# A change to a kernel

A Trainium2 kernel in raw Bass. Each change is traced through the code before it is run; then its result is given, and at the end why.

## The inputs

From the reference program:

~~~python
D_MODEL = 1024
BATCH = 1
SEQ = 512
DEPTH = 2
D_BRANCH = 512
M_HEADS = 4
M_HEAD_DIM = D_BRANCH // M_HEADS
M_CHUNK = 64
M_CONV = 4
R_BLOCKS = 8
R_BLOCK_DIM = D_BRANCH // R_BLOCKS
R_CONV = 4
R_C = 8.0
A_HEADS = 8
A_HEAD_DIM = D_BRANCH // A_HEADS
IDX_HEADS = 8
IDX_DIM = 64
TOPK_MAX = 256
Q_BLOCK = 128
ROPE_THETA = 10000.0
D_FF = 3 * D_MODEL
FFN_CONV = 3
EPS = 1e-6
IN_SPLITS = (
    2 * D_BRANCH,
    D_BRANCH,
    D_BRANCH,
    M_HEADS,
    M_HEADS,
    D_BRANCH,
    D_BRANCH,
    D_BRANCH,
    D_BRANCH,
    D_BRANCH,
    IDX_HEADS * IDX_DIM,
    IDX_DIM,
    IDX_HEADS,
    3 * D_MODEL,
)
N_IN = sum(IN_SPLITS)
CHUNK = 64
D_RWKV = D_MODEL // 2
HEAD_SIZE = 64
N_HEADS = D_RWKV // HEAD_SIZE
D_DECAY_LORA = max(32, int(round(1.8 * D_MODEL ** 0.5 / 32)) * 32)
D_AAA_LORA = max(32, int(round(1.8 * D_MODEL ** 0.5 / 32)) * 32)
D_MV_LORA = max(32, int(round(0.7 * D_MODEL ** 0.5 / 32)) * 32)
D_POOL = D_MODEL // 2
N_MOD = 6 * D_MODEL
def setup_inputs(seed=0):
    out = dict(first_inputs(seed))
    for name, value in second_inputs(seed + 1).items():
        if name != "x":
            out[name + "_2"] = value
    return out
def setup_inputs(seed=0):
    import zlib
    import numpy as np
    out = dict(_drawn_inputs(seed))
    spreads = {}
    factors = {'mlstm_conv_b': 5.5,
     'mlstm_i_bias': 64.0,
     'mlstm_norm': 5.305,
     'rglru_b_a': 44.713,
     'rglru_b_x': 23.775,
     'ffn_conv_b': 3.239,
     'norm_final': 2.729,
     'v_down_2': 2.987,
     'mu_v_2': 7.021,
     'w_up_2': 8.0,
     'a0_2': 8.0,
     'v0_2': 64.0,
     'v_up_2': 2.956,
     'k_k_2': 15.22,
     'k_a_2': 4.192,
     'lnx_g_2': 10.987,
     'lnx_b_2': 60.595,
     'pool_scale_2': 9.388,
     'norm_ffn': 4.118,
     'norm2_g_2': 3.491}
    for name, (base, spread) in spreads.items():
        noise = np.random.default_rng([zlib.crc32(name.encode()), seed]).standard_normal(out[name].shape)
        drawn = base * np.exp(spread * noise) if base else spread * noise
        out[name] = __import__('jax').numpy.asarray(drawn.astype(out[name].dtype))
    for name, factor in factors.items():
        out[name] = (out[name] * factor).astype(out[name].dtype)
    return out
~~~

## The kernel

This version passes the check below. Parts that the changes do not touch are left out, as marked.

~~~python
import math
from collections import namedtuple
from contextlib import ExitStack, contextmanager
import numpy as np
import concourse.bass as bass
from concourse import mybir
FP32 = mybir.dt.float32
FP32R = mybir.dt.float32r
ALU = mybir.AluOpType
ACT = mybir.ActivationFunctionType
AX = mybir.AxisListType
P = 128
D = 1024
S = 512
DEPTH = 2
KD = D // P
ST = S // P
# ... lines 18 to 31 left out
CH = 64
NCH = S // CH
NP = 4
# ... lines 35 to 43 left out
    cols = {}
# ... lines 45 to 71 left out
class Core:
# ... lines 73 to 79 left out
    def sem(self, name):
        if name not in self.sems:
            if name not in self.idle and self.made < self.MOST:
                self.idle[name] = self.ctx.enter_context(self.nc.semaphore(name))
                self.made += 1
            self.sems[name] = self.idle.pop(name if name in self.idle else next(iter(self.idle)))
        if name not in self.used and not name.startswith(self.LASTING):
            self.used.append(name)
        return self.sems[name]
    @contextmanager
    def stage(self):
# ... lines 91 to 93 left out
        first = [n for n in nums if n - 1 not in nums]
        last = [n for n in nums if n + 1 not in nums]
# ... lines 96 to 108 left out
        self.core = core
# ... lines 110 to 177 left out
        after = self.sections[at + len(names):at + len(names) + 1] if more else []
# ... lines 179 to 193 left out
class Kernel:
    SQ, NTMP, RSTD, ROWS = 17, 12, 14, 27
    def __init__(self, tag, other=None, nc=None, ctx=None, const_dram=None):
# ... lines 197 to 204 left out
        self.core = core = Core(nc, ctx)
# ... lines 206 to 210 left out
        self.cols = core.sb("param_cols", [P, 2, P])
        self.small = core.sb("small", [P, 300])
        flat = core.sb("arena", [P, 52 * S + 16])
        self.arena = flat[:, 0:52 * S].rearrange("p (a n) -> p a n", n=S)
# ... lines 215 to 218 left out
        self.ps = ctx.enter_context(nc.psum_tensor("banks", [P, 8, S], FP32))
# ... lines 220 to 226 left out
    def c(self, name):
        a, b = CONST_COLS[name]
        return self.const[:, a:b]
    def col(self, name, j=0):
# ... lines 231 to 238 left out
    def params(self, bank=5):
        nc, core, ps = self.nc, self.core, self.ps
        zero, came, turned, cols_ok = (core.sem(self.tag + "rows_zero"), core.sem(self.tag + "param_in"),
# ... lines 242 to 258 left out
        def dve_part(dve):
            dve.wait_ge(turned, 1)
# ... lines 261 to 308 left out
        sem = self.core.sem
# ... lines 310 to 323 left out
    def six_dve(self, dve, n, j):
        def add(to, other):
            self.nc.vector.tensor_tensor(self.sq(to), self.sq(to), self.sq(other), ALU.add).then_inc(n.pair, 1)
# ... lines 327 to 337 left out
    def sum_columns(self, pe, n, sq, cols, first, last):
# ... lines 339 to 341 left out
        for t in range(ST):
            ins = self.nc.tensor.matmul(self.ps[:, 4 + t, 0:w], sq[:, t * P:t * P + P], cols,
# ... lines 344 to 347 left out
    def spread_pe(self, pe, n, rstd, bank, wait=True):
        if wait:
            pe.wait_ge(n.rstd, 1)
        for t in range(ST):
            ins = self.nc.tensor.matmul(self.ps[:, bank, t * P:t * P + P], rstd[:, t:t + 1].to_broadcast([P, P]),
                                        self.c("ident"), start=True, stop=True)
        ins.then_inc(n.spread, 1)
# ... lines 355 to 433 left out
    def merge(self, srcs, gate, acc_at, prod_at, out, first_bank=None, last_gates=None):
        nc, core, ring, ps, A = self.nc, self.core, self.ring, self.ps, self.arena
        u = self.u0["branch"]
        sem = core.sem
# ... lines 438 to 444 left out
        def act_part(act):
            for b in range(n_br):
# ... lines 447 to 449 left out
                if b or not first_made:
                    nc.scalar.activation(dst, self.tiles(srcs[b], 4), ACT.Copy).then_inc(y_hi, 1)
# ... lines 452 to 486 left out
        def dve_part(dve):
            def lo_of(b):
                dve.wait_ge(y_hi, b + 1 - first_made)
                hl = slice(4 * (b % 2), 4 * (b % 2) + 4)
                nc.vector.tensor_tensor(self.lo[:, hl, :], self.tiles(srcs[b], 4),
                                        self.hi[:, hl, :].bitcast(FP32), ALU.subtract).then_inc(y_lo, 1)
# ... lines 493 to 526 left out
class Outer:
    def __init__(self, k, tag, name, pairs, source, base=0, gate=None, first=2, cut=False):
        self.cut, self.tag = cut, tag
        self.k, self.pairs, self.source, self.base, self.gate, self.first = k, pairs, source, base, gate, first
# ... lines 531 to 545 left out
    def hi(self, act, i, s):
        self.k.nc.scalar.activation(self.k.hi[:, self.at(i, s), :], self.source(i, s), ACT.Copy).then_inc(self.hi_ok, 1)
    def lo(self, dve, i, s):
        k = self.k
        dve.wait_ge(self.hi_ok, i * 2 + (s + 1))
        k.nc.vector.tensor_tensor(k.lo[:, self.at(i, s), :], self.source(i, s), k.hi[:, self.at(i, s), :].bitcast(FP32),
                                  ALU.subtract).then_inc(self.lo_ok, 1)
    def slot_pe(self, pe, i, s, first):
# ... lines 554 to 559 left out
        for kk in range(width):
            op = self.base + 2 * s + kk
            for m in range(KD):
# ... lines 563 to 565 left out
                ins = three_pass(k.nc, k.ps[:, m, :], (wh[:, kk, cols], wl[:, kk, cols]),
                                 (k.hi[:, op, :], k.lo[:, op, :]), first and kk == 0, False)
                if kk == 0 and m == 0:
                    ins.then_inc(ring.tile[s], 1)
                elif kk == width - 1 and m == KD - 1:
                    ins.then_inc(ring.done[s], 1)
    def last_pe(self, pe, between):
# ... lines 573 to 577 left out
        for n, m in enumerate(self.order):
            cols = slice(m * P, m * P + P)
            for kk in (0, 1):
                op = self.base + 2 * s + kk
                ins = three_pass(k.nc, k.ps[:, m, :], (wh[:, kk, cols], wl[:, kk, cols]),
                                 (k.hi[:, op, :], k.lo[:, op, :]), False, kk == 1)
                if n == 0 and kk == 0:
                    ins.then_inc(ring.tile[s], 1)
                elif n == KD - 1 and kk == 1:
                    ins.then_inc(ring.done[s], 1)
                elif kk == 1:
                    ins.then_inc(self.tile_ok, 1)
            between(n)
    def early(self):
        last = self.pairs - 1
# ... lines 593 to 691 left out
    def norm_twice(self, nxt):
        k, n, last_u = self.k, self.n, self.u0 + self.pairs
        ps, nc = k.ps, k.nc
# ... lines 695 to 735 left out
        def final_x(dve):
            dve.wait_ge(n.spread, 2)
            for m in range(KD):
                g = nxt.col("first_gain", m)
                ins = nc.vector.scalar_tensor_tensor(k.x[:, m, :], k.x[:, m, :], g, ps[:, 5, :], ALU.mult, ALU.mult)
            ins.then_inc(k.core.sem("x_final"), 1)
# ... lines 742 to 744 left out
class First(Kernel):
    AQ, AK, AV, QI, KI, SC, YB, T = 0, 4, 8, 12, 16, 17, 21, 25
# ... lines 747 to 819 left out
    def top_rounds(self, dve, qt, r0, r1):
        A, w, best = self.arena, (qt + 1) * P, self.small[:, 0:8]
        total = A[:, self.SC + qt, 0:w]
        left = A[:, self.SC, 2 * P:2 * P + w] if qt == 1 else A[:, self.AV + 2, 0:w]
# ... lines 824 to 831 left out
    def branch_inputs(self, n, rope_dram, small_dram, before, after=None, raw=None):
        nc, core, ring, ps, A = self.nc, self.core, self.ring, self.ps, self.arena
        u, sem, pad = self.u0, core.sem, self.pad
        i_bias, f_bias, w_a, w_x = small_dram
        cos, sin = A[:, 46, :], A[:, 47, :]
        turned = [A[:, self.T, :], A[:, self.T + 1, :]]
# ... lines 838 to 853 left out
        LT = [A[:, self.QI + 1 + i, :] for i in range(3)]
# ... lines 855 to 859 left out
        table_in, turn_ok, turn_used = sem("table_in"), sem("turned"), sem("turned_used")
# ... lines 861 to 1043 left out
        def rope_act(act, i, u_, b):
            self.wait_tile(act, u_, b)
            act.wait_ge(turn_used, i)
            for q in range(4):
                ins = nc.scalar.activation(turned[b % 2][32 * q:32 * q + 32, :],
                                           ps[32 * swapped(q):32 * swapped(q) + 32, b, :], ACT.Copy)
            ins.then_inc(turn_ok, 1)
# ... lines 1051 to 1059 left out
        def pad_act(act, i, u_, b):
# ... lines 1061 to 1063 left out
            nc.scalar.activation(pad[b % 2][:, 3:3 + S], ps[:, b, :], ACT.Copy).then_inc(ring.bank_free[b], 1)
# ... lines 1065 to 1074 left out
        def lru_gates_act(act, j):
# ... lines 1076 to 1080 left out
            for m, name in ((0, "lru_ba"), (1, "lru_bx")):
                for q in (0, 1):
                    r = slice(64 * q, 64 * q + 64)
                    ins = nc.scalar.activation(LT[m][r, :], ps[64 * m:64 * m + 64, 4 + q, :], ACT.Sigmoid,
                                               bias=self.col(name, j)[r, :])
                ins.then_inc(rl_ok, 1)
# ... lines 1087 to 1096 left out
        def act_part(act):
# ... lines 1098 to 1100 left out
            for q in range(4):
                ins = nc.scalar.activation(turned[1][32 * q:32 * q + 32, :],
                                           ps[32 * swapped(q):32 * swapped(q) + 32, 1, :], ACT.Copy)
            ins.then_inc(turn_ok, 1)
# ... lines 1105 to 1147 left out
            for b in range(4):
                self.wait_tile(act, u["mv"], 3)
                nc.scalar.activation(self.values[:, b, :, 0:P], ps[:, b, :].rearrange("p (h d) -> p h d", h=4),
                                     ACT.Copy).then_inc(ring.bank_free[b], 1)
# ... lines 1152 to 1195 left out
            for h in (0, 1):
# ... lines 1197 to 1201 left out
                nc.scalar.activation(A[:, self.YA + h, :], ps[:, turn_bank[h], :], ACT.Copy,
                                     scale=self.col("mlstm_norm", h)).then_inc(yt_used, 1)
            for b in range(4):
                self.wait_tile(act, u["av"], 3)
                nc.scalar.activation(A[:, self.AV + b, :], ps[:, b, :], ACT.Copy).then_inc(ring.bank_free[b], 1)
        tt_, ts_, stt_ = nc.vector.tensor_tensor, nc.vector.tensor_scalar, nc.vector.scalar_tensor_tensor
        def rope_dve(dve, i, dst, b):
# ... lines 1209 to 1212 left out
            tt_(dst, dst, turned[b % 2], ALU.add).then_inc(turn_used, 1)
# ... lines 1214 to 1253 left out
        def conv_dve(dve, i, b, w, j, dst, taps, jw):
# ... lines 1255 to 1257 left out
            for t in range(1, taps):
                dve.drain()
                ins = stt_(dst, src[:, t:t + S], self.col(w + "_w", jw + t * self.conv_tiles[w]), dst,
                           ALU.mult, ALU.add)
            ins.then_inc(conv_ok, 1)
        def gap_dve(dve, h):
# ... lines 1264 to 1266 left out
            for j in range(ST):
                e = prob[:, off[j]:off[j] + S - j * P]
                ts_(e, ps[:, 7, j * P:S], am[:, j, h:h + 1], 0.0, ALU.subtract, ALU.max).then_inc(gap, 1)
# ... lines 1270 to 1278 left out
        def value_dve(dve, h):
            head = lambda v: v[:, 4 * h:4 * h + 4]
            blocks = lambda v: v.rearrange("p (t d) -> p t d", t=ST)
            wide = lambda v: head(v).unsqueeze(2).to_broadcast([P, ST, P])
# ... lines 1283 to 1294 left out
            tt_(y, value_at[:, :, 0:P], wide(rcp), ALU.mult).then_inc(pv_used, 1)
# ... lines 1296 to 1300 left out
            tt_(y, y, wide(stat), ALU.add).then_inc(cent, 1)
# ... lines 1302 to 1468 left out
    def gates_attention(self):
        nc, core, ring, ps, A = self.nc, self.core, self.ring, self.ps, self.arena
        u = self.u0["gates"]
        sem = core.sem
        att, biased, negmax, p_sum, p_t, pt_ok, pt_used, y_ps, y_ok, yt, yt_ok = (
            sem("att"), sem("att_biased"), sem("neg_max"), sem("probs"), sem("probs_t"), sem("probs_t_ok"),
            sem("pv_done"), sem("y_ps"), sem("y_tm"), sem("y_t"), sem("y_t_used"))
# ... lines 1476 to 1479 left out
        SC = 64 ** -0.5
# ... lines 1481 to 1568 left out
        def att_act(act, n0):
            qt = order[n0]
            n = (qt + 1) * P
            for h in range(A_HEADS):
# ... lines 1573 to 1579 left out
                nc.scalar.activation(prob_t[c % 2][:, 0:n], ps[:, 5, 0:n], ACT.Copy).then_inc(pt_ok, 1)
# ... lines 1581 to 1619 left out
        def att_dve(dve, n0):
# ... lines 1621 to 1640 left out
            nc.vector.tensor_tensor(A[:, self.SC + qt, :].rearrange("p (h d) -> p h d", h=A_HEADS),
                                    ps[:, 6, :].rearrange("p (h d) -> p h d", h=A_HEADS),
                                    tot.unsqueeze(2).to_broadcast([P, A_HEADS, 64]), ALU.mult).then_inc(y_ok, 1)
# ... lines 1644 to 1674 left out
    def ffn_up(self, n, ada, mod_at, params, down):
        adav = ada.rearrange("(k p) n -> p k n", p=P)
        ada_w, acc, turned = self.tiles(0, KD), self.arena[:, 20, :], self.arena[:, 9, :]
# ... lines 1678 to 1682 left out
        nc, core, ring, ps, A = self.nc, self.core, self.ring, self.ps, self.arena
        u = self.u0["up"]
        sem = core.sem
# ... lines 1686 to 1691 left out
        LAST = 11
# ... lines 1693 to 1700 left out
                        last = nc.tensor.matmul(ps[32 * r:32 * r + 32, 4, 0:48], self.c("ident2")[:, 32 * g:32 * g + 32],
                                                columns[:, r, :], start=(g == 0), stop=(g == 1))
# ... lines 1703 to 1708 left out
        def act_part(act):
            act.wait_ge(pad_zero, 1)
            def turn(i):
                act.wait_ge(ada_used, i + 1)
                act.dma_start(ada_w, adav[:, :, bass.ds(i * 512, 512)]).then_inc(ada_in, 16)
                for t in (0, 1):
                    self.wait_tile(act, i + u, t)
                    nc.scalar.activation(pad[t][:, 3:3 + S], ps[:, t, :], ACT.Copy)\
                        .then_inc(ring.bank_free[t], 1)
                    act.drain().then_inc(pad_ok, 1)
                self.schedule.hi(act, i + (u + 1), 0)
                for t in (0, 1):
                    act.wait_ge(conv_ok, i * 2 + (t + 1))
                    nc.scalar.activation(g[t], g[t], ACT.Gelu_apprx_tanh).then_inc(gelu_ok, 1)
# ... lines 1723 to 1730 left out
        def dve_part(dve):
# ... lines 1732 to 1734 left out
            def conv(i):
                for t in (0, 1):
# ... lines 1737 to 1741 left out
                    for k in (1, 2):
                        dve.drain()
                        ins = nc.vector.scalar_tensor_tensor(g[t], pad[t][:, 1 + k:1 + k + S], w[k], g[t],
                                                             ALU.mult, ALU.add)
                    ins.then_inc(conv_ok, 1)
            def condition(i):
                dve.wait_ge(ada_in, i * 16 + 16)
                nc.vector.tensor_scalar(acc, ada_w[:, 0, :], c_act[:, 0:1], None, ALU.mult)
                for k in range(1, KD):
                    dve.drain()
                    ins = nc.vector.scalar_tensor_tensor(acc, ada_w[:, k, :], c_act[:, k:k + 1], acc,
                                                         ALU.mult, ALU.add)
                ins.then_inc(ada_used, 1)
# ... lines 1755 to 1772 left out
            condition(LAST).then_inc(mod_sums, 1)
# ... lines 1774 to 1784 left out
        def bank_ready(pe, m):
            if m < 4:
                pe.wait_ge(ring.bank_free[m], u + LAST + 1)
# ... lines 1788 to 1794 left out
        A = self.arena
# ... lines 1796 to 1852 left out
class Second(Kernel):
    R, K, V, B, KK, G, GG, YB = 0, 4, 8, 12, 16, 20, 24, 28
# ... lines 1855 to 1857 left out
    KB_TM, V_TM, BB_TM = 40, 32, 44
# ... lines 1859 to 1874 left out
    def sections(self, w_in, v_down, proj_a, proj_b, w_out, gu, down):
# ... lines 1876 to 1880 left out
        def columns(v, first, other=SLOT, step=512):
# ... lines 1882 to 1894 left out
        half = lambda b: b[:, 0:1024]
# ... lines 1896 to 1927 left out
    def inputs(self, n, pool_w, lora_w, x_final, final_x=None):
        nc, core, ring, ps, A = self.nc, self.core, self.ring, self.ps, self.arena
        u = self.u0
        sem = core.sem
# ... lines 1932 to 1934 left out
        wide = A[:, 42:44, :].rearrange("p a n -> p (a n)")[:, 0:S + 16]
# ... lines 1936 to 1941 left out
        W = 16
        mu_buf, mu_row, _ = self.param_at["mu"]
        def shift_act(act, n, u_, b):
            self.wait_tile(act, u_, b)
            act.wait_ge(shift_ok, n)
            nc.scalar.activation(pad[b % 2][:, W:W + S], ps[:, b, :], ACT.Copy).then_inc(ring.bank_free[b], 1)
# ... lines 1948 to 1955 left out
        def pool_out(act, g):
            act.wait_ge(pool_prod, g + 1)
            nc.scalar.activation(A[:, self.YB + g, :], ps[:, 4 + g, :], ACT.Copy,
                                 scale=self.col("pool_scale", g)).then_inc(pool_read, 1)
# ... lines 1960 to 2002 left out
        def pool_step(act, g):
# ... lines 2004 to 2007 left out
            nc.scalar.activation(pad[0][:, W:W + S], ps[:, g, :], ACT.Copy).then_inc(ring.bank_free[g], 1)
# ... lines 2009 to 2092 left out
    def prepare(self, v_first):
        nc, core, ring, ps, A = self.nc, self.core, self.ring, self.ps, self.arena
        u = self.u0["gates_b"]
        sem = core.sem
# ... lines 2097 to 2103 left out
        t_ok, t_used = sem("tm_turned"), sem("tm_used")
        WUA, GU0, GUV = (A[:, self.LW + j, :] for j in range(3))
        L0, L1, L2 = (A[:, self.LORA + j, :] for j in range(3))
        T = [A[:, self.TMP + j, :] for j in range(4)]
# ... lines 2108 to 2133 left out
        def pe_part(pe):
# ... lines 2135 to 2165 left out
            for n, (src, _, g) in enumerate(jobs):
                if n == 0:
                    pe.wait_ge(gg, 4)
                elif n == 1 and self.l:
                    pe.wait_ge(vv, 4)
                elif n == 2:
                    pe.wait_ge(root, 4)
                elif n == 3:
                    pe.wait_ge(bv_ok, 4)
                elif n == 4:
# ... lines 2176 to 2179 left out
                for cc in (0, 1):
                    for pr in range(NP):
                        for h in (0, 1):
                            q = self.halves(h)
                            col = (cc * NP + pr) * CH
                            tok = (2 * g + cc) * CH
                            last = nc.tensor.matmul(ps[q, turn_bank[n % 4], col:col + CH], A[q, src + pr, tok:tok + CH],
                                                    self.c("ident")[q, q], start=True, stop=True)
                last.then_inc(t_ok, 1)
# ... lines 2189 to 2196 left out
        def act_part(act):
            for j in range(4):
# ... lines 2199 to 2201 left out
                nc.scalar.activation(T[0], ps[:, 4, :], ACT.Sigmoid, bias=self.col("w0", j)).then_inc(dec, 1)
                nc.scalar.activation(A[:, self.B + j, :], ps[:, 5, :], ACT.Sigmoid, bias=self.col("a0", j))\
                    .then_inc(aa, 1)
                if self.l:
                    act.wait_ge(lora_v, j + 1)
                    nc.scalar.activation(T[1], ps[:, 7, :], ACT.Sigmoid, bias=self.col("v0", j)).then_inc(vv, 1)
                nc.scalar.activation(A[:, self.GG + j, :], ps[:, 6, :], ACT.Copy).then_inc(gg, 1)
# ... lines 2209 to 2224 left out
            for n, (_, dst, g) in enumerate(jobs):
                act.wait_ge(t_ok, n + 1)
                nc.scalar.activation(A[:, dst + g, :], ps[:, turn_bank[n % 4], :], ACT.Copy,
# ... lines 2228 to 2230 left out
        def dve_part(dve):
# ... lines 2232 to 2235 left out
            for j in range(4):
                r, kx, v, b, kk, g, vf = (A[:, x + j, :] for x in (self.R, self.K, self.V, self.B, self.KK,
                                                                   self.G, self.VF))
                ts_(kk, kx, self.col("k_k", j), None, ALU.mult)
# ... lines 2240 to 2245 left out
                if self.l:
                    tt_(X0, vf, v, ALU.subtract)
# ... lines 2248 to 2254 left out
                ts_(X0, b, 1.0, self.col("k_a", j), ALU.subtract, ALU.mult)
# ... lines 2256 to 2258 left out
                stt_(T[3], r, self.col("r_k", j), kx, ALU.mult, ALU.mult).then_inc(rk_ok, 1)
# ... lines 2260 to 2274 left out
                k3, e3 = (y.rearrange("p (c t) -> p c t", t=CH) for y in (kk, T[0]))
                tt_(k3[:, :, 1:CH], k3[:, :, 1:CH], e3[:, :, 0:CH - 1], ALU.mult)
                tt_(kx, kx, T[1], ALU.mult)
                tt_(b, b, T[1], ALU.mult)
                nc.vector.tensor_copy(egl[:, 8 * j:8 * j + 8].unsqueeze(2), e3[:, :, CH - 1:CH])
# ... lines 2280 to 2284 left out
                self.schedule.lo(dve, u + 3, s)
        return Parts(sp_part, pe_part, act_part, dve_part)
    def halves(self, h):
        return slice(64 * h, 64 * h + 64)
    def scan(self):
        nc, core, ps, A = self.nc, self.core, self.ps, self.arena
        sem = core.sem
        AT, W = A[:, 48, :], A[:, 49, :]
# ... lines 2293 to 2309 stand in the diff
                                                            sem("scan_y_read"))
        wide = lambda m: m.unsqueeze(1).to_broadcast([P, 8, CH])
        as3 = lambda v: v.rearrange("p (u n) -> p u n", n=CH)
        LEVELS = (2, 4, 8, 16, 32)
        cols = lambda cc, pr: slice((cc * NP + pr) * CH, (cc * NP + pr) * CH + CH)
        quarter = lambda pr: slice(pr * CH, pr * CH + CH)
        upper = lambda pr: slice(256 + pr * CH, 256 + pr * CH + CH)
        LAST = len(LEVELS) - 1
        def pe_part(pe):
            def key_products(g, cc, pr, bank, left):
                tok = slice((2 * g + cc) * CH, (2 * g + cc) * CH + CH)
                for h in (0, 1):
                    q = self.halves(h)
                    out = ps[q, bank + cc, :].rearrange("p (a n) -> p a n", a=2)[:, :, quarter(pr)]
                    last = nc.tensor.matmul(out, A[q, left + pr, tok], A[q, self.R + pr:self.KK + pr + 1:self.KK, tok],
                                            start=True, stop=True)
                return last
            def start_products(g):
                for cc in (0, 1):
                    for pr in range(NP):
                        last = key_products(g, cc, pr, 0, self.B)
                last.then_inc(start_ps, 1)
            def outer_products(g):
                for cc in (0, 1):
                    for pr in range(NP):
                        last = key_products(g, cc, pr, 2, self.K)
                last.then_inc(outer_ps, 1)
            def output(g, cc, pr):
                tok = slice((2 * g + cc) * CH, (2 * g + cc) * CH + CH)
                for h in (0, 1):
# ... lines 2340 to 2354 stand in the diff
                pe.wait_ge(r_ok, 2 * g + cc + 1)
# ... lines 2356 to 2365 stand in the diff
                    q, col = self.halves(h), cols(cc, pr)
# ... lines 2367 to 2401 stand in the diff
                pe.wait_ge(s_ok, 2 * g + 1)
                for pr in range(NP):
                    last = right_side(g, 0, pr)
                last.then_inc(r_ps, 1)
            for b in range(4):
                pe.wait_ge(self.ring.bank_free[b], self.u0["gates_a"] + 1)
            start_products(0)
            outer_products(0)
            pe.wait_ge(sem("tm_used"), 12)
            for g in range(-1, 3):
                k = g + 1
                if g >= 0:
                    first_right(g)
                pe.wait_ge(a_ok, k + 1)
# ... lines 2416 to 2421 stand in the diff
                            elif n == 2:
                                pe.wait_ge(pk_ok, g + 1)
                                pe.wait_ge(pb_ok, g + 1)
                                if g:
                                    pe.wait_ge(y_used, 2 * g)
                            elif n == 4:
                                pe.wait_ge(u_ok, 2 * g + 2)
                        for pr in range(NP):
                            last = w_product(cc, pr)
                            if g >= 0:
                                if n == 1 and pr % 2:
                                    s = update(g, 0, 2 * cc + pr // 2)
                                elif n == 2 and pr % 2:
                                    y = output(g, 0, 2 * cc + pr // 2)
                                elif n == 4 and pr % 2:
                                    s = update(g, 1, 2 * cc + pr // 2)
                        last.then_inc(w_ps, 1)
                    if g >= 0:
                        if n == 1 or n == 4:
                            s.then_inc(s_ps, 1)
                        elif n == 2:
                            y.then_inc(y_ps, 1)
                            pe.wait_ge(s_ok, 2 * g + 2)
                            for pr in range(NP):
                                last = right_side(g, 1, pr)
# ... lines 2447 to 2454 stand in the diff
                if g >= 0:
                    pe.wait_ge(y_used, 2 * g + 1)
# ... lines 2457 to 2463 stand in the diff
            for pr in range(NP):
                last = update(3, 0, pr)
            last.then_inc(s_ps, 1)
            pe.wait_ge(pk_ok, 4)
            pe.wait_ge(pb_ok, 4)
            pe.wait_ge(y_used, 6)
            for pr in range(NP):
                last = output(3, 0, pr)
            last.then_inc(y_ps, 1)
            pe.wait_ge(s_ok, 8)
            for pr in range(NP):
                last = right_side(3, 1, pr)
            last.then_inc(r_ps, 1)
            solve(3, 1)
            pe.wait_ge(u_ok, 8)
            pe.wait_ge(y_used, 7)
            for pr in range(NP):
                last = output(3, 1, pr)
            last.then_inc(y_ps, 1)
# ... lines 2483 to 2498 stand in the diff
                                     ACT.Copy).then_inc(y_used, 1)
            def keep_right(c):
                act.wait_ge(r_ps, c + 1)
# ... lines 2502 to 2511 stand in the diff
                keep_output(g, 0)
                keep_right(2 * g + 1)
# ... lines 2514 to 2520 stand in the diff
            half = lambda v, cc: v.rearrange("p (c n) -> p c n", c=2)[:, cc, :]
            both = lambda v: v.rearrange("p b (u n) -> p b u n", n=CH)
# ... lines 2523 to 2545 stand in the diff
                last.then_inc(pb_ok, 1)
            def next_state(c):
                old, new = state[c % 2], state[1 - c % 2]
                dve.wait_ge(s_ps, c + 1)
# ... lines 2550 to 2598 stand in the diff
    def mixed(self):
        nc, core, ring, ps, A = self.nc, self.core, self.ring, self.ps, self.arena
        u = self.u0["gates_a"] + 1
        sem = core.sem
        cent, sq_ok, var_ok, root, y_ok, yt, y_out = (sem("centred"), sem("sq_tm"), sem("var"), sem("std"),
                                                      sem("y_tm"), sem("y_t"), sem("y_affine"))
        spent, half_hi, half_lo, pool_in = sem("gate_spent"), sem("branch_half_hi"), sem("branch_half_lo"), sem("pool_in")
        y = self.tiles(self.KB_TM, 4).rearrange("p g (u n) -> p (g u) n", n=CH)
        sq = self.tiles(self.V_TM, 4).rearrange("p g (u n) -> p (g u) n", n=CH)
        stat = self.small[:, 32:64]
        wide = lambda v: v.unsqueeze(2).to_broadcast([P, 32, CH])
        y_read, keys_read = sem("scan_y_read"), sem("rhs_ps")
        def sp_part(sp):
            sp.wait_ge(keys_read, NCH)
            sp.wait_ge(sem("pool_kept"), 16)
            sp.dma_start(self.tiles(self.KK, 4), self.kept_pool).then_inc(pool_in, 16)
        def pe_part(pe):
# ... lines 2616 to 2618 left out
            for pr in range(NP):
                for c in range(NCH):
                    for h in (0, 1):
                        q = self.halves(h)
                        col = ((c % 2) * NP + pr) * CH
                        last = nc.tensor.matmul(ps[q, 4 + pr, c * CH:c * CH + CH],
                                                A[q, self.KB_TM + c // 2, col:col + CH],
# ... lines 2626 to 2630 left out
        def act_part(act):
# ... lines 2632 to 2640 left out
            for s in (0, 1):
                act.wait_ge(spent, s + 1)
                nc.scalar.activation(self.hi[:, 2 * s:2 * s + 2, :], self.tiles(self.KK + 2 * s, 2), ACT.Copy)\
# ... lines 2644 to 2646 left out
            for pr in range(NP):
                act.wait_ge(yt, pr + 1)
                nc.scalar.activation(A[:, self.R + pr, :], ps[:, 4 + pr, :], ACT.Identity,
                                     scale=self.col("lnx_g", pr), bias=self.col("lnx_b", pr)).then_inc(y_out, 1)
            act.wait_ge(sem("y_gated"), 1)
        def dve_part(dve):
# ... lines 2653 to 2656 left out
            ts_(stat, stat, -1.0 / CH, None, ALU.mult)
            dve.drain()
            tt_(y, y, wide(stat), ALU.add).then_inc(cent, 1)
# ... lines 2660 to 2662 left out
            ts_(stat, stat, 1.0 / CH, EPS_GN, ALU.mult, ALU.add).then_inc(var_ok, 1)
# ... lines 2664 to 2666 left out
            tt_(y, y, wide(stat), ALU.mult).then_inc(y_ok, 1)
            self.schedule.lo(dve, u + 1, 0)
            for s in (0, 1):
                dve.wait_ge(half_hi, s + 1)
                nc.vector.tensor_tensor(self.lo[:, 2 * s:2 * s + 2, :], self.tiles(self.KK + 2 * s, 2),
                                        self.hi[:, 2 * s:2 * s + 2, :].bitcast(FP32), ALU.subtract).then_inc(half_lo, 1)
            self.schedule.lo(dve, u + 1, 1)
            for pr in range(NP):
# ... lines 2675 to 2681 left out
    def gate_up(self, n, params, down):
        nc, core, ring, ps, A = self.nc, self.core, self.ring, self.ps, self.arena
# ... lines 2684 to 2686 left out
        LAST = 10
        def pe_part(pe):
            self.pe_first(pe, u, n)
            with pe.Fori(1, LAST) as i:
                self.pe_feature(pe, i + u)
            self.pe_feature(pe, u + LAST, spent, (lambda: params.pe(pe)) if params else None)
        def act_part(act):
            def turn(i):
                for t in (0, 1):
                    self.wait_tile(act, i + u, t)
                    act.wait_ge(used, i * 2 + (t + 1))
                    nc.scalar.activation(g[t], ps[:, t, :], ACT.Silu).then_inc(silu_ok, 1)
                self.schedule.hi(act, i + (u + 1), 0)
            with act.Fori(0, LAST) as i:
                turn(i)
                self.schedule.hi(act, i + (u + 1), 1)
            turn(LAST)
# ... lines 2704 to 2706 left out
            self.schedule.hi(act, u + LAST + 1, 1)
        def dve_part(dve):
# ... lines 2709 to 2716 left out
            with dve.Fori(0, LAST) as i:
# ... lines 2718 to 2721 left out
            self.schedule.lo(dve, u + LAST + 1, 0)
            if params:
                params.dve(dve)
            product(LAST, 0)
            for s in (0, 1):
                down.lo(dve, 0, s)
            product(LAST, 1)
            self.schedule.lo(dve, u + LAST + 1, 1)
        def bank_ready(pe, m):
            if m < 4:
                pe.wait_ge(ring.bank_free[m], u + LAST + 1)
            elif m == 5 and params:
# ... lines 2734 to 2736 left out
    def output(self, down, out):
        nc, core, ps, A = self.nc, self.core, self.ps, self.arena
        sem = core.sem
        x_ok, sq_ok, sq_sum, scaled = sem("f_x"), sem("f_squared"), sem("f_sq_sum"), sem("f_scaled")
# ... lines 2741 to 2754 left out
        def turn(pe, m, ts):
            for t in ts:
                last = nc.tensor.transpose(ps[:, m // 4 * 4 + t, m % 4 * P:m % 4 * P + P],
                                           self.x[:, m, t * P:t * P + P], self.c("ident"))
            return last
# ... lines 2760 to 2781 left out
        def act_part(act):
            down.act(act)
            for m in range(KD):
                act.wait_ge(x_ok, m + 1)
# ... lines 2786 to 2840 left out
        after = self.down.early() if nxt else self.output(self.down, out_dram)
# ... lines 2842 to 2958 left out
        core = f[0].core
# ... lines 2960 to 2969 left out
def opening(k, x_dram, pos_dram, c_dram, const_dram, rope_scratch, small_dram):
    nc, core, ps, A = k.nc, k.core, k.ps, k.arena
# ... lines 2972 to 3008 left out
    def raw_act(act, tiles, banks):
        for m, b in zip(tiles, banks):
            act.wait_ge(raw_t, m + 1)
            nc.scalar.activation(k.x[:, m, :], ps[:, b, :], ACT.Copy).then_inc(n.x, 1)
# ... lines 3013 to 3075 left out
    def dve_part(dve):
        ts_, tt_, stt_ = nc.vector.tensor_scalar, nc.vector.tensor_tensor, nc.vector.scalar_tensor_tensor
# ... lines 3078 to 3118 left out
        for m in range(KD):
            dve.wait_ge(n.hi, m + 1)
            stt_(k.lo[:, m, :], ps[:, bank_of[m], :], k.col("norm_mix", m), k.hi[:, m, :].bitcast(FP32),
                 ALU.mult, ALU.subtract).then_inc(n.lo, 1)
# ... lines 3123 to 3151 left out
~~~

## The check

Each version is built for the chip and then run in the instruction-level simulator with its race detector on. The run must end, and the outputs must be finite and agree with the reference within bounds. A version can fail by a data race, a semaphore race, a deadlock, NaN or inf, wrong values, a read of memory that it has not written, or a refusal by the build. The simulator fills memory that was never written with NaN and refuses most reads of bytes that still belong to an earlier tile.

## Change 1, to the kernel above

~~~diff
--- before.py
+++ after.py
@@ -2293,17 +2293,15 @@
         XX = [A[:, 50 + cc, :] for cc in (0, 1)]
         AKT, PKT = (A[:, 8 + j, :] for j in range(2))
         PBT = (A[:, 10, :], A[:, 23, :])
-        state, U = ([A[:, t, i * 256:i * 256 + 256] for i in (0, 1)] for t in (11, 20))
+        state = [A[:, 11, i * 256:i * 256 + 256] for i in (0, 1)]
+        U, first = A[:, 20, 0:256], A[:, 20:22, 256:512]
         rhs, inverse = A[:, 21, 0:256], A[:, 22, :]
-        first = (A[:, 23, :], A[:, 23, :], AKT, AKT)
         w_bank = (6, 7)
-        xt_bank, x_bank = (0, 2), (1, 3)
-        x_pair = (ps[:, 0:2, 0:256], ps[:, 2:4, 0:256])
         S_BANK, Y_BANK = 4, 5
         egl = self.small[:, 0:32].rearrange("p (j c) -> p j c", c=NCH)
         start_ps, a_ok, final = sem("products"), sem("factor_ok"), sem("inverse_ok")
         outer_ps, ak_ok, pk_ok, pb_ok = sem("outer_products"), sem("ak_ok"), sem("pk_ok"), sem("pb_ok")
-        t_ok, xt_ok = sem("start_ok"), sem("start_turned")
+        t_ok, xt_ok = sem("start_ok"), sem("turned_ok")
         w_ps, w_ok, x_ps, x_ok = sem("w_ps"), sem("w_ok"), sem("x_ps"), sem("x_ok")
         r_ps, r_ok, u_ps, u_ok, y_ps, s_ps, s_ok, y_used = (sem("rhs_ps"), sem("rhs_ok"), sem("u_ps"), sem("u_ok"),
                                                             sem("scan_y"), sem("state_ps"), sem("state_ok"),
@@ -2340,15 +2338,14 @@
                     q, col, o = self.halves(h), cols(cc, pr), quarter(pr)
                     nc.tensor.matmul(ps[q, Y_BANK, o], A[q, self.R + pr, tok], state[cc][q, o], start=True, stop=False)
                     nc.tensor.matmul(ps[q, Y_BANK, o], PKT[q, col], A[q, self.V_TM + g, col], start=False, stop=False)
-                    last = nc.tensor.matmul(ps[q, Y_BANK, o], PBT[g % 2][q, col], U[cc][q, o], start=False, stop=True)
+                    last = nc.tensor.matmul(ps[q, Y_BANK, o], PBT[g % 2][q, col], U[q, o], start=False, stop=True)
                 return last
             def right_side(g, cc, pr):
                 tok = slice((2 * g + cc) * CH, (2 * g + cc) * CH + CH)
                 for h in (0, 1):
-                    q, other, col = self.halves(h), self.halves(1 - h), cols(cc, pr)
-                    nc.tensor.matmul(ps[other, S_BANK, quarter(pr)], A[q, self.KK + pr, tok],
-                                     state[cc][q, quarter(pr)], start=True, stop=False)
-                    last = nc.tensor.matmul(ps[other, S_BANK, quarter(pr)], AKT[q, col], A[q, self.V_TM + g, col],
+                    q, col, o = self.halves(h), cols(cc, pr), quarter(pr)
+                    nc.tensor.matmul(ps[q, S_BANK, o], A[q, self.KK + pr, tok], state[cc][q, o], start=True, stop=False)
+                    last = nc.tensor.matmul(ps[q, S_BANK, o], AKT[q, col], A[q, self.V_TM + g, col],
                                             start=False, stop=True)
                 return last
             def solve(g, cc):
@@ -2356,10 +2353,9 @@
                 pe.wait_ge(final, 2 * g + cc + 1)
                 for pr in range(NP):
                     for h in (0, 1):
-                        other = self.halves(1 - h)
-                        last = nc.tensor.matmul(ps[self.halves(h), S_BANK, upper(pr)],
-                                                inverse[other, cc * 256 + pr * CH:cc * 256 + pr * CH + CH],
-                                                rhs[other, quarter(pr)], start=True, stop=True)
+                        q = self.halves(h)
+                        last = nc.tensor.matmul(ps[q, S_BANK, upper(pr)], inverse[q, cols(cc, pr)], rhs[q, quarter(pr)],
+                                                start=True, stop=True)
                 last.then_inc(u_ps, 1)
             def update(g, cc, pr):
                 for h in (0, 1):
@@ -2367,35 +2363,28 @@
                     nc.tensor.matmul(ps[q, S_BANK, quarter(pr)], A[q, self.KB_TM + g, col], A[q, self.V_TM + g, col],
                                      start=True, stop=False)
                     last = nc.tensor.matmul(ps[q, S_BANK, quarter(pr)], A[q, self.BB_TM + g, col],
-                                            U[cc][q, quarter(pr)], start=False, stop=True)
+                                            U[q, quarter(pr)], start=False, stop=True)
                 return last
             def w_product(cc, pr):
                 for h in (0, 1):
-                    q, other = self.halves(h), self.halves(1 - h)
-                    last = nc.tensor.matmul(ps[other, w_bank[cc], quarter(pr)], AT[q, cols(cc, pr)],
-                                            XX[cc][q, upper(pr)], start=True, stop=True)
+                    q = self.halves(h)
+                    last = nc.tensor.matmul(ps[q, w_bank[cc], quarter(pr)], AT[q, cols(cc, pr)], XX[cc][q, upper(pr)],
+                                            start=True, stop=True)
                 return last
             def x_products(k, n):
                 for cc in (0, 1):
+                    if n == 0:
+                        pe.wait_ge(t_ok, k + 1)
+                    else:
+                        pe.wait_ge(xt_ok, 8 * k + 2 * (n - 1) + cc + 1)
                     pe.wait_ge(w_ok, 10 * k + 2 * n + cc + 1)
-                    if n == 0:
-                        pe.wait_ge(xt_ok, 2 * k + cc + 1)
-                        if cc == 0:
-                            pe.wait_ge(pb_ok, k + 1)
-                        else:
-                            pe.wait_ge(ak_ok, max(k, 1))
-                            pe.wait_ge(pk_ok, max(k, 1))
                     for pr in range(NP):
                         for h in (0, 1):
-                            q, other, col = self.halves(h), self.halves(1 - h), cols(cc, pr)
-                            if n < LAST:
-                                nc.tensor.matmul(ps[q, x_bank[cc], quarter(pr)], XX[cc][other, quarter(pr)],
-                                                 W[other, col], start=True, stop=True)
-                                last = nc.tensor.matmul(ps[other, xt_bank[cc], quarter(pr)], W[other, col],
-                                                        XX[cc][other, quarter(pr)], start=True, stop=True)
-                            else:
-                                last = nc.tensor.matmul(ps[other, w_bank[cc], upper(pr)], W[other, col],
-                                                        XX[cc][other, quarter(pr)], start=True, stop=True)
+                            q = self.halves(h)
+                            turned = first[q, cc, quarter(pr)] if n == 0 else XX[cc][q, quarter(pr)]
+                            factor = W[q, cols(cc, pr)]
+                            left, right = (turned, factor) if n < LAST else (factor, turned)
+                            last = nc.tensor.matmul(ps[q, w_bank[cc], upper(pr)], left, right, start=True, stop=True)
                     last.then_inc(x_ps, 1)
             def first_right(g):
                 pe.wait_ge(ak_ok, g + 1)
@@ -2416,6 +2405,8 @@
                 for n in range(LAST + 1):
                     for cc in (0, 1):
                         pe.wait_ge(x_ok, 10 * k + 2 * n + cc + 1)
+                        if n == 0 and k:
+                            pe.wait_ge(final, 2 * g + cc + 1)
                         if g >= 0 and cc == 0:
                             if n == 1:
                                 pe.wait_ge(u_ok, 2 * g + 1)
@@ -2447,8 +2438,13 @@
                             last.then_inc(r_ps, 1)
                         elif n == 3:
                             solve(g, 1)
-                    if n == LAST and k < 3:
+                    if n == 2 and k < 3:
+                        pe.wait_ge(pb_ok, k + 1)
                         start_products(k + 1)
+                    elif n == 3 and g >= 0:
+                        pe.wait_ge(ak_ok, k)
+                        pe.wait_ge(pk_ok, k)
+                        outer_products(k)
                     x_products(k, n)
                     if g >= 0 and n == 0:
                         solve(g, 0)
@@ -2457,7 +2453,6 @@
                     for pr in range(NP):
                         last = output(g, 1, pr)
                     last.then_inc(y_ps, 1)
-                    outer_products(k)
             first_right(3)
             solve(3, 0)
             pe.wait_ge(u_ok, 7)
@@ -2483,16 +2478,9 @@
         def act_part(act):
             def factor(g):
                 act.wait_ge(start_ps, g + 1)
+                if g:
+                    act.wait_ge(w_ps, 10 * g)
                 nc.scalar.activation(AT.rearrange("p (b n) -> p b n", b=2), ps[:, 0:2, 256:512], ACT.Copy).then_inc(a_ok, 1)
-            def cross_start(g):
-                act.wait_ge(t_ok, g + 1)
-                for cc in (0, 1):
-                    if g:
-                        act.wait_ge(final, 2 * g - 1 + cc)
-                    for h in (0, 1):
-                        ins = nc.scalar.activation(XX[cc][self.halves(1 - h), 0:256],
-                                                   first[g][self.halves(h), cc * 256:cc * 256 + 256], ACT.Copy)
-                    ins.then_inc(xt_ok, 1)
             def keep_output(g, cc):
                 act.wait_ge(y_ps, 2 * g + cc + 1)
                 nc.scalar.activation(A[:, self.KB_TM + g, cc * 256:cc * 256 + 256], ps[:, Y_BANK, 0:256],
@@ -2502,10 +2490,9 @@
                 nc.scalar.activation(rhs, ps[:, S_BANK, 0:256], ACT.Copy).then_inc(r_ok, 1)
             def keep_solution(c):
                 act.wait_ge(u_ps, c + 1)
-                nc.scalar.activation(U[c % 2], ps[:, S_BANK, 256:512], ACT.Copy).then_inc(u_ok, 1)
+                nc.scalar.activation(U, ps[:, S_BANK, 256:512], ACT.Copy).then_inc(u_ok, 1)
             for g in (0, 1):
                 factor(g)
-                cross_start(g)
             for g in range(4):
                 keep_right(2 * g)
                 keep_solution(2 * g)
@@ -2514,7 +2501,6 @@
                 keep_solution(2 * g + 1)
                 if g < 2:
                     factor(g + 2)
-                    cross_start(g + 2)
                 keep_output(g, 1)
         def dve_part(dve):
             tt_, stt_ = nc.vector.tensor_tensor, nc.vector.scalar_tensor_tensor
@@ -2523,23 +2509,23 @@
             halves = lambda v: v.rearrange("p (b n) -> p b n", b=2)
             four = lambda m: m.unsqueeze(1).unsqueeze(1).to_broadcast([P, 2, NP, CH])
             def first_level(g):
-                dve.wait_ge(a_ok, g + 1)
-                if g:
-                    dve.wait_ge(xt_ok, 2 * g)
-                tt_(as3(first[g]), both(ps[:, 0:2, 256:512]), four(self.c("levelT1")), ALU.mult)
+                dve.wait_ge(start_ps, g + 1)
+                if g == 0:
+                    dve.wait_ge(a_ok, 1)
+                tt_(both(first), both(ps[:, 0:2, 256:512]), four(self.c("levelT1")), ALU.mult)
                 dve.drain()
-                tt_(as3(first[g]), wide(self.c("ident2")), as3(first[g]), ALU.subtract)
+                tt_(both(first), four(self.c("ident2")), both(first), ALU.subtract)
                 dve.drain().then_inc(t_ok, 1)
-            def first_inverse(g, cc):
-                nc.vector.transpose(XX[cc][:, 256:512], half(first[g], cc))
-                dve.drain().then_inc(x_ok, 1)
+            def first_inverse():
+                for cc in (0, 1):
+                    nc.vector.transpose(XX[cc][:, 256:512], first[:, cc, :]).then_inc(x_ok, 1)
             def key_mask(g):
                 dve.wait_ge(outer_ps, g + 1)
                 tt_(both(halves(AKT)), both(ps[:, 2:4, 256:512]), four(self.c("upper")), ALU.mult).then_inc(ak_ok, 1)
             def output_mask(g):
                 tt_(both(halves(PKT)), both(ps[:, 2:4, 0:256]), four(self.c("upper_eq")), ALU.mult).then_inc(pk_ok, 1)
             def solution_mask(g):
-                dve.wait_ge(start_ps, g + 1)
+                dve.wait_ge(a_ok, g + 1)
                 for cc in (0, 1):
                     last = stt_(as3(half(PBT[g % 2], cc)), as3(ps[:, cc, 0:256]), -1.0,
                                 self.c("upper_eq").unsqueeze(1).to_broadcast([P, NP, CH]), ALU.mult, ALU.mult)
@@ -2550,49 +2536,52 @@
                 tt_(new, old, ps[:, S_BANK, 0:256], ALU.add)
                 dve.drain()
                 tt_(as3(new), as3(new), egl[:, :, c:c + 1].to_broadcast([P, NP, CH]), ALU.mult).then_inc(s_ok, 1)
+            def w_mask(k, n, cc):
+                level = self.c(f"level{LEVELS[n]}").unsqueeze(1).to_broadcast([P, NP, CH])
+                dve.wait_ge(w_ps, 10 * k + 2 * n + cc + 1)
+                tt_(as3(half(W, cc)), as3(ps[:, w_bank[cc], 0:256]), level, ALU.mult).then_inc(w_ok, 1)
+            def inverse_step(k, n, cc):
+                dve.wait_ge(x_ps, 10 * k + 2 * n + cc + 1)
+                x = XX[cc][:, 256:512]
+                tt_(x, x, ps[:, w_bank[cc], 256:512], ALU.subtract).then_inc(x_ok, 1)
+            def turn(cc):
+                nc.vector.transpose(XX[cc][:, 0:256], XX[cc][:, 256:512]).then_inc(xt_ok, 1)
             dve.wait_ge(sem("tm_turned"), 12)
             nc.vector.memset(state[0], 0.0).then_inc(s_ok, 1)
             first_level(0)
-            for cc in (0, 1):
-                first_inverse(0, cc)
-            key_mask(0)
-            output_mask(0)
-            solution_mask(0)
+            first_inverse()
             for g in range(-1, 3):
                 k = g + 1
-                if g > 0:
-                    dve.wait_ge(xt_ok, 2 * k + 2)
-                    key_mask(g)
-                if g >= 0:
-                    if g == 0:
-                        dve.wait_ge(xt_ok, 2 * k + 2)
-                    solution_mask(k)
-                for n, lv in enumerate(LEVELS):
-                    level = self.c(f"level{lv}").unsqueeze(1).to_broadcast([P, NP, CH])
-                    for cc in (0, 1):
-                        dve.wait_ge(w_ps, 10 * k + 2 * n + cc + 1)
-                        tt_(as3(half(W, cc)), as3(ps[:, w_bank[cc], 0:256]), level, ALU.mult).then_inc(w_ok, 1)
-                    if g >= 0:
-                        if n == 0 and g:
-                            output_mask(g)
-                        elif n == 1:
-                            next_state(2 * g)
-                        elif n == 4:
-                            next_state(2 * g + 1)
-                    if n == LAST and k < 3:
+                w_mask(k, 0, 0)
+                w_mask(k, 0, 1)
+                solution_mask(k)
+                for n in range(LAST):
+                    if g > 0 and n == 0:
+                        output_mask(g)
+                    elif g < 0 and n == 0:
+                        key_mask(0)
+                    elif g < 0 and n == 1:
+                        output_mask(0)
+                    elif g >= 0 and n == 1:
+                        next_state(2 * g)
+                    elif n == 3 and k < 3:
                         first_level(k + 1)
                     for cc in (0, 1):
-                        dve.wait_ge(x_ps, 10 * k + 2 * n + cc + 1)
-                        if n < LAST:
-                            xx = XX[cc].rearrange("p (b n) -> p b n", b=2)
-                            tt_(xx, xx, x_pair[cc], ALU.subtract)
-                            dve.drain().then_inc(x_ok, 1)
-                        else:
-                            tt_(half(inverse, cc), XX[cc][:, 0:256], ps[:, w_bank[cc], 256:512], ALU.subtract)\
-                                .then_inc(final, 1)
-                            if k < 3:
-                                first_inverse(k + 1, cc)
-            key_mask(3)
+                        inverse_step(k, n, cc)
+                    dve.drain()
+                    for cc in (0, 1):
+                        turn(cc)
+                        w_mask(k, n + 1, cc)
+                if k < 3:
+                    dve.drain()
+                    first_inverse()
+                if g >= 0:
+                    next_state(2 * g + 1)
+                for cc in (0, 1):
+                    dve.wait_ge(x_ps, 10 * k + 2 * LAST + cc + 1)
+                    tt_(half(inverse, cc), XX[cc][:, 0:256], ps[:, w_bank[cc], 256:512], ALU.subtract).then_inc(final, 1)
+                if g >= 0:
+                    key_mask(k)
             output_mask(3)
             next_state(6)
         return Parts(None, pe_part, act_part, dve_part)
~~~

### Trace

1. The hunks in order.
- Names: `U` shrinks to `A[:, 20, 0:256]`; `first` becomes tiles 20 and 21, columns 256:512, for all groups; `x_bank`, `xt_bank` and `x_pair` go; `xt_ok` is renamed `"turned_ok"`.
- `output`, `right_side`, `solve`, `update`, `w_product`: single `U`, and operands stay in the same half `q`.
- `x_products`: one product per step, into the upper half of bank 6 or 7; new waits `t_ok`, `xt_ok`.
- PE loop: a `final` wait at n == 0; `start_products(k+1)` moves to n == 2, `outer_products(k)` to n == 3.
- ACT: `cross_start` goes; `factor` gains `w_ps >= 10*g`.
- DVE: `first_level`, `first_inverse` and `solution_mask` are altered, the loop is rewritten, `turn` is added.

2. Counts per iteration k.
- `x_ok`: `first_inverse` 2, `inverse_step` for n = 0..3 gives 8, so 10. PE waits `10 * k + 2 * n + cc + 1`, at most 10k+10.
- `w_ok`: 2 + 8 = 10.
- `xt_ok`: `turn` runs 4 × 2 = 8 times. The wait `8 * k + 2 * (n - 1) + cc + 1` runs from 8k+1 to 8k+8.
- `w_ps` and `x_ps`: 10 each. `final`: 2. `t_ok`: 1.
All match for k = 0, 1 and 3, and the increments on each of these come from one engine.

3. Does the math survive half-to-half? Previously the W product landed in `other`, and W, the turned X and the inverse lived there; `rhs` as well. Now `w_product`, `x_products`, `right_side` and `solve` all contract and write in `q`, and `cols(cc, pr)` equals the old `cc * 256 + pr * CH`. For n < LAST, left = turned and right = W, as in the old X product; for LAST, left = W and right = turned, as before. At n = 0 turned is `first` itself, which the old `cross_start` copied. Consistent.

4. Does `turn` give a true transpose? The Trainium skill's VectorE page says the DVE transposes 32×32 blocks independently. Turns follow n = 0..3, levels 2 to 16, when the inverse is still block diagonal in 32×32 blocks and the off-diagonal blocks are zero. Level 32 enters only in `final`, which is never turned. Exact.

5. Row tiles: could two row tiles write one bank × quadrant? Row half 0 writes partitions 0–63 and row half 64 writes 64–127, so quadrants differ. The PSUM page sets the collision at bank × quadrant. Closed.

6. Banks 0 and 1: ACT `factor` and DVE `first_level` both read `ps[:, 0:2, 256:512]` after `start_ps`, and for g > 0 `first_level` has no `a_ok` wait. Can they overlap?
- g = 0: DVE waits `a_ok` 1. Ordered.
- g = 1: `factor(1)` waits `w_ps` 10, which is w_product(0, 4, 1). That waits `x_ok` 10, from `inverse_step(0, 3, 1)`, which DVE issues after `first_level(1)` and its drain. So ACT starts only once DVE has finished.
- g = 3: `w_ps` 30 needs `x_ok` 30, again after `first_level(3)`.
Then `solution_mask(k)` waits `a_ok, g + 1` before touching those banks again. Closed by `act.wait_ge(w_ps, 10 * g)`, which also protects AT from overwriting under w_product n = 4.

7. PE rewriting banks 0 and 1: `start_products(k+1)` waits `pb_ok` k+1. `solution_mask(k)` follows `first_level(k)` in DVE order, and `a_ok` k+1 was already waited at the loop top. Both readers are done.

8. Banks 2 and 3: `outer_products(0)` is issued before the loop; key_mask(0) and output_mask(0) run at k = 0, n = 0 and 1. At k = 1, n == 3 PE waits `ak_ok` 1 and `pk_ok` 1, then outer_products(1); key_mask(1) at the end of k = 1 waits `outer_ps` 2; output_mask(1) runs at k = 2, n = 0; at k = 2, n == 3 PE waits 2 and 2. At k = 3: waits 3 and 3, then key_mask(3), then output_mask(3) after the loop. No reader is overrun.

9. Banks 6 and 7, now with lower and upper parts used by PE and DVE. w_product(k, n+1, 0) waits the `x_ok` of `inverse_step(k, n, 0)`, so bank 6 is released while DVE is on bank 7. `x_products` waits `w_ok` per cc. Across iterations the upper part is still to be read by `final`: the new `pe.wait_ge(final, 2 * g + cc + 1)` holds w_product(k, 0, cc), with g = k−1. Closed per bank.

10. SBUF reuse.
- XX upper: `first_inverse` for k+1 runs after `w_mask(k, 4, 1)`, which waited `w_ps` 10k+10; PE's last reader is done. A drain separates it from `turn`.
- XX lower: `turn` follows both `inverse_step` waits on `x_ps`. `final` reads the n = 3 turn through `x_ps`, itself behind `xt_ok`.
- `first`: first_level(k+1) at n == 3 follows the DVE wait on the n = 0 `x_ps`.
- W: w_mask(k, n+1, cc) follows the `x_ps` waits.
- `inverse`: `final` of k follows x_ps n = 4; solve(k−1, 1), its old reader, is issued at n == 3.
- AKT and PKT: key_mask(k) likewise follows right_side(k−1, 1); output_mask(g) follows w_mask(k, 0, 1), which follows output(g−1, 1).

11. Single `U`: keep_solution(1) waits `u_ps` 2, from solve(0, 1) at n == 3, after update(0, 0) at n == 1 and output(0, 0) at n == 2. keep_solution(2) waits solve(1, 0), after output(0, 1). In the tail solve(3, 1) follows output(3, 0). MATMULs complete in order by the TensorE page, so no reader remains.

12. Do tiles 20 and 21, upper columns, collide with `G` = 20..23? `rhs` and `U` already took those tiles' other columns, and DVE waits `tm_turned` 12 first. Tile 21 columns 256:512 are new; prepare's remaining lines are left out, so a late reader of G there is not visible. Likewise, whether `"turned_ok"` is used elsewhere in the same stage lies in lines left out.

13. Deadlock at k = 1. PE: first_right(0) needs `ak_ok` 1 and `s_ok` 1; `a_ok` 2 needs factor(1), whose `w_ps` 10 came at k = 0. ACT then runs keep_right(0) and keep_solution(0). DVE n = 1: next_state(0) waits `s_ps` 1, PE's n == 1 update, which needs `u_ok` 1 and `x_ok` from n = 0, both earlier. PE n == 2 waits `pk_ok` 1, then `s_ok` 2: given. PE n == 4 waits `u_ok` 2: ACT has keep_output(0, 0), keep_right(1), keep_solution(1) before factor(2). DVE's next_state(1) waits `s_ps` 2 from n == 4, before x_products(1, 4). Last trip: key_mask(3), output_mask(3) and next_state(6) meet the tail waits `ak_ok` 4, `pk_ok` 4, `s_ok` 8. No cycle.

14. DVE neighbours and shapes: `both(first)` is [P, 2, 4, 64], matching `four`. The inverse-to-turn and first_level dependencies have drains. No read of unwritten bytes shows.

15. Forecast: no fault found. The riskiest new access is `first_level` reading banks 0 and 1 without `a_ok`, closed by `act.wait_ge(w_ps, 10 * g)`. The unseen reuse of `"turned_ok"` and of tile 21 remains as residual doubt; a pass is expected.

Verdict before the run: it passes the check (chance of passing: 88 in 100).

### Result

The version failed with a data race.

~~~text
RaceCondition: Single-core race (core 0)
WRITE(arena) without proper synchronization with prior op READ(arena) which is PE instruction #11116, but this WRITE is only synchronized with PE instructions through #11114.
Prior Instruction I-15722 :  PE Matmult out=[dt.float32@banks_set+2560:[[4096, 64], [1, 64]]] in=[dt.float32@arena_set+17664:[[26640, 64], [1, 64]], dt.float32@arena_set+4864:[[26640, 64], [1, 64]]] start_tensor_calc=False stop_tensor_calc=False tile_size=(64, 64) tile_position=(0, 0) 
Current Instruction I-18258 : DVE TensorTensor out=[dt.float32@arena_set+4608:[[26640, 128], [1, 512]]] in=[dt.float32@banks_set+1024:[[4096, 128], [512, 2], [1, 256]], dt.float32@consts_set+832:[[1410, 128], [0, 2], [0, 4], [1, 64]]] op=AluOpType.mult  update:S[lru_w_in]++1
~~~

## Trying a fix

The WRITE at arena 4608 is tile 9, `PKT`, from banks 2 and 3: `output_mask`. The READ takes `PKT` at 4864 (column 256) and tile 34 at 17664, into bank 5: the second matmul of `output(2, 1, 0)`. The writer is therefore the post-loop `output_mask(3)`. DVE's latest PE waits are `x_ps` 40 and `outer_ps` 4; the PE issues `output(2, 1, pr)` after both, in the same trip. Formerly `outer_products(3)` followed that output, so `outer_ps` 4 covered it; moving `outer_products(k)` to n == 3 removed this. Step 10's ordering by `w_mask(k, 0, 1)` covers only the in-loop calls; no trip follows group 2. The repair needs completion of `output(2, 1)`: `y_ps` 6, the third group's second output. Waiting there keeps the earlier products.

~~~diff
--- before.py
+++ after.py
@@ -2583,4 +2583,5 @@
                 if g >= 0:
                     key_mask(k)
+            dve.wait_ge(y_ps, 6)
             output_mask(3)
             next_state(6)
~~~

`y_ps` reaches 6 on the last matmul of `output(2, 1, 3)`, so every `PKT` reader of group 2 is finished. The next increment comes later on the same engine and itself waits `pk_ok` 4. No cycle arises: that output needs `u_ok` 6 and `y_used` 5, neither behind `output_mask(3)`. The other in-loop `PKT` and `AKT` writes recount as ordered. Reuse of tile 21 or `"turned_ok"` in left-out lines remains the main risk. Chance of passing: 90 in 100.

The patched version passed the check.

The run confirms that waiting for `y_ps` 6 removes the race and that no second fault shows under this check; the patched version was not run on a chip. The wait cures the fault. Placing `output_mask(3)` behind `next_state(6)` would also serve: its `s_ps` 7 comes after `output(2, 1)`, but from the later `update(3, 0)`.

## Why change 1 failed

The deciding rule comes from the overview page of the Trainium skill: engines run their own instruction streams and are ordered only by semaphores. A chip could overwrite `PKT` before the matmul reads it, and give wrong outputs.

The trace in hindsight. Step 10 went wrong: "output_mask(g) follows w_mask(k, 0, 1), which follows output(g−1, 1)". That holds for g = 1 and 2, which run inside the loop at k = g + 1. It was extended without checking to g = 3, whose `output_mask(3)` stands after the loop with no later `w_mask` before it.

Step 8 followed the same tail, "key_mask(3), then output_mask(3) after the loop", but asked only about banks 2 and 3. Step 13 asked only whether the tail's waits are met. Neither asked which wait covers the last reader of `PKT`.

The printed diff showed it: `-                    outer_products(k)` stood directly after the loop that issues `output(g, 1, pr)`. Listing DVE's waits before `output_mask(3)` and finding where the PE gives each one would have exposed the gap. The no-fault finding of step 15 falls with this.

To carry over. When a producer block is moved earlier on one engine's queue, list every read and write that its semaphore used to cover by standing later in that queue, and recheck each access behind that wait that conflicts with one of them, any copy that stands after a loop included.
